# A change to a kernel

A Trainium2 kernel in raw Bass. Each change is traced through the code before it is run; then its result is given, and at the end why.

## The inputs

From the reference program:

~~~python
D_MODEL = 1024
BATCH = 1
SEQ = 256
DEPTH = 1
N_META = 16
CHUNK = 128
META_PAD = (-N_META) % CHUNK
RET_HEADS = 8
RET_DK = 64
RET_DV = 128
RET_QK_W = RET_HEADS * RET_DK
RET_V_W = RET_HEADS * RET_DV
MLA_HEADS = 8
MLA_Q_RANK = 384
MLA_KV_RANK = 256
MLA_NOPE = 64
MLA_ROPE = 32
MLA_DV = 64
MLA_QK = MLA_NOPE + MLA_ROPE
D_FF = ((-(-8 * D_MODEL // 3) + 255) // 256) * 256
ROPE_BASE = 10000.0
RMS_EPS = 1e-6
GN_EPS = 1e-5
SPLIT_SIZES = (RET_QK_W, RET_QK_W, RET_V_W, RET_V_W, MLA_Q_RANK, MLA_KV_RANK, MLA_ROPE, D_MODEL, D_MODEL)
SPLIT_IDX = tuple(int(s) for s in np.cumsum(SPLIT_SIZES)[:-1])
D_IN = int(sum(SPLIT_SIZES))
DEPTH_2 = 2
N_EVEN = (DEPTH_2 + 1) // 2
N_ODD = DEPTH_2 // 2
MIX_W = D_MODEL
A_WIDTH = MIX_W // 2
A_GROUPS = 8
A_GDIM = A_WIDTH // A_GROUPS
B_WIDTH = MIX_W // 2
B_HEADS = 8
B_HDIM = B_WIDTH // B_HEADS
QBLOCK = 128
C_HEADS = 4
C_V = MIX_W // C_HEADS
C_QK = C_V // 2
C_CHUNK = 128
CONV_W = 4
D_FF_2 = 4 * D_MODEL
EPS = 1e-6
def setup_inputs(seed=0):
    out = dict(first_inputs(seed))
    for name, value in second_inputs(seed + 1).items():
        if name != "x":
            out[name + "_2"] = value
    return out
def setup_inputs(seed=0):
    import zlib
    import numpy as np
    out = dict(_drawn_inputs(seed))
    spreads = {}
    factors = {'norm_mix_w': 2.985,
     'ret_gn_w': 6.405,
     'mla_q_norm_w': 8.0,
     'mla_kv_norm_w': 8.0,
     'norm_ffn_w': 3.245,
     'sg_ln_g_2': 3.972,
     'sg_ln_b_2': 8.0,
     'sb_q_norm_g_2': 5.48,
     'sb_k_norm_g_2': 5.459,
     'od_conv_b_2': 8.0,
     'od_i_b_2': 64.0,
     'od_out_norm_g_2': 3.643}
    for name, (base, spread) in spreads.items():
        noise = np.random.default_rng([zlib.crc32(name.encode()), seed]).standard_normal(out[name].shape)
        drawn = base * np.exp(spread * noise) if base else spread * noise
        out[name] = jnp.asarray(drawn.astype(out[name].dtype))
    for name, factor in factors.items():
        out[name] = (out[name] * factor).astype(out[name].dtype)
    return out
~~~

## The kernel

This version passes the check below. Parts that the changes do not touch are left out, as marked.

~~~python
from contextlib import ExitStack
import concourse.bass as bass
from concourse import mybir
F32 = mybir.dt.float32
F32R = mybir.dt.float32r
ALU = mybir.AluOpType
ACT = mybir.ActivationFunctionType
AX_X = mybir.AxisListType.X
P = 128
D = 1024
KT = D // P
S = 256
META = 16
L = S + META
HEADS = 8
D_FF, D_MLP = 2816, 4096
W_CHUNK = 2048
RING = 4
AHEAD = 2
EPS, GN_EPS = 1e-6, 1e-5
KEY_BLOCKS = [(0, 128), (128, 128), (256, 16)]
CONST_COLS = {}
_at = 0
for _name, _w in (("ident", 128), ("ones", 128), ("ones_half", 128), ("neg_tri", 128), ("neg_ones", 128),
                  ("rot_ret", 128), ("rot_mla", 96), ("cos_ret", L), ("sin_ret", L), ("cos_mla", L),
                  ("sin_mla", L), ("rel", 3 * S)):
    CONST_COLS[_name] = (_at, _w)
    _at += _w
N_CONST = _at
LATE_COLS = {}
_at = 0
# ... lines 32 to 34 left out
N_LATE = _at
PAR_COLS = {}
# ... lines 37 to 42 left out
N_PAR = _at
REGION = {"f1": 3200, "f2": 2176, "f3": 2112, "f4": 2112, "f5": 2048, "f6": 2304}
class Lane:
    def __init__(self, engine, sems, step):
        self.engine, self.sems, self.step = engine, sems, step
        self.base, self.here, self.i, self.per = {}, {}, None, {}
    def value(self, name):
        v = self.base.get(name, 0) + self.here.get(name, 0)
        return v if self.i is None or not self.per.get(name) else self.i * self.per[name] + v
    def post(self, ins, name):
        ins.then_inc(self.sems[name], 1)
        self.here[name] = self.here.get(name, 0) + 1
        self.engine.wait_ge(self.sems[name], self.value(name))
    def run(self, ins):
        self.post(ins, self.step)
    def enter(self, i, per):
        self.flush()
        self.i, self.per = i, per
    def leave(self, turns):
        assert self.here == {k: v for k, v in self.per.items() if v}, (self.here, self.per)
        for k, v in self.per.items():
            self.base[k] = self.base.get(k, 0) + v * turns
        self.here, self.i, self.per = {}, None, {}
    def flush(self):
        for k, v in self.here.items():
            self.base[k] = self.base.get(k, 0) + v
        self.here = {}
class Sems(dict):
    def __init__(self, make):
        super().__init__()
        self.make = make
    def __missing__(self, name):
        self[name] = self.make(name)
        return self[name]
def at(f, n, i):
    return f(n) if i is None else i * (f(n + RING) - f(n)) + f(n)
def plan_chunks(w):
    chunks, index = [], {}
    def add(name, *parts):
        index[name] = len(chunks)
        chunks.append(parts)
    def cols(ap, c0, width, kt=KT):
        v = ap.rearrange("(k p) n -> p k n", p=P)
        return (lambda m: v[:, :, c0:c0 + width]), kt, width
    def stripe(name, ap, c0, n, width=256, kt=KT):
        for j in range(n):
            add(f"{name}{j}", cols(ap, c0 + j * width, width, kt))
    w_in = w["w_in"][0]
    stripe("rq", w_in, 0, 2)
    stripe("rk", w_in, 512, 2)
    stripe("rv", w_in, 1024, 4)
    add("c0", cols(w_in, 3072, 256))
    add("c1", cols(w_in, 3328, 256))
    add("c2", cols(w_in, 3584, 160))
    stripe("rg", w_in, 2048, 4)
    stripe("gm", w_in, 4768, 4)
    stripe("uq", w["w_uq"][0], 0, 2, 384, 3)
    add("ukv", cols(w["w_uk"][0], 0, 512, 2), cols(w["w_uv"][0], 0, 512, 2))
    stripe("ro", w["w_ret_out"][0], 0, 4)
    stripe("gr", w_in, 3744, 4)
    stripe("mo", w["w_mla_out"][0], 0, 2, 512, 4)
    stripe("wo", w["w_o"][0], 0, 4)
    def hidden_stream(tag, n, up, down):
        for k in range(n):
            add(f"{tag}A{k}", *up(k))
            if k >= 1:
                add(f"{tag}B{k - 1}", *down(k - 1))
        add(f"{tag}B{n - 1}", *down(n - 1))
    def up_cols(ap, width):
        v = ap.rearrange("(k p) n -> p k n", p=P)
        return lambda k: ((lambda c: v[:, :, bass.ds(c * width, width)]), KT, width, k)
    def down_rows(ap, kt):
        v = ap.rearrange("(b k p) n -> b p k n", p=P, k=kt)
        return lambda k: ((lambda c: v[bass.ds(c, 1)].rearrange("b p k n -> (b p) k n")), kt, D, k)
    gate, upp = up_cols(w["w_ffn_gate"][0], 128), up_cols(w["w_ffn_up"][0], 128)
    half = w["w_ffn_down"][0]
    ffn_down = down_rows(half, 1)
    hidden_stream("ffn", D_FF // P, lambda k: (gate(k), upp(k)), lambda k: (ffn_down(k),))
    ev = w["ev_w_in_2"][0]
    stripe("sq", ev, 1024, 2)
    stripe("sk", ev, 1536, 2)
    stripe("sv", ev, 2048, 2)
    stripe("za", ev, 0, 4)
    stripe("eo", w["ev_w_out_2"][0], 0, 4)
    m1, m2 = up_cols(w["mlp_w1_2"][0], 256), down_rows(w["mlp_w2_2"][0], 2)
    hidden_stream("m0", D_MLP // 256, lambda k: (m1(k),), lambda k: (m2(k),))
    od = w["od_w_in_2"][0]
    add("gates", cols(od, 3072, 8))
    stripe("qk", od, 0, 4)
    stripe("ov", od, 1024, 4)
    stripe("og", od, 2048, 4)
    stripe("oo", w["od_w_out_2"][0], 0, 4)
    n1, n2 = up_cols(w["mlp_w1_2"][1], 256), down_rows(w["mlp_w2_2"][1], 2)
    hidden_stream("m1", D_MLP // 256, lambda k: (n1(k),), lambda k: (n2(k),))
    return chunks, index
def build(nc, w, params, consts, late, ln_gb, out):
    chunks, index = plan_chunks(w)
    landed, total = [], [0] * RING
    for n, parts in enumerate(chunks):
        total[n % RING] += 16 * len(parts)
        landed.append(total[n % RING])
    def width_of(n):
        return sum(p[1] * p[2] for p in chunks[n])
    with ExitStack() as ctx:
        def sb(name, shape, dt=F32):
            return ctx.enter_context(nc.sbuf_tensor(name, shape, dt))
        sems = Sems(lambda name: ctx.enter_context(nc.semaphore(name)))
        raw = sb("raw", [P, RING, W_CHUNK])
        whi = sb("whi", [P, RING, W_CHUNK], F32R)
        wlo = sb("wlo", [P, RING, W_CHUNK], F32R)
        x_all = sb("x_all", [P, KT, L])
        x2 = x_all[:, :, META:L]
# ... lines 155 to 162 left out
        proj = ctx.enter_context(nc.psum_tensor("proj", [P, 4, 512], F32))
        aux = ctx.enter_context(nc.psum_tensor("aux", [P, 4, 512], F32))
        def C(name):
            a, n = CONST_COLS[name]
            return cst[:, a:a + n]
        def V(name, j=0):
            a, _ = PAR_COLS[name]
            return par[:, a + j:a + j + 1]
        late_at = CONST_COLS["rot_ret"][0]
        def LC(name):
            a, n = LATE_COLS[name]
            return cst[:, late_at + a:late_at + a + n]
        def f(name, a, *dims):
            n = 1
            for d in dims:
                n *= d
            ap = reg[name][:, a:a + n]
            if len(dims) == 1:
                return ap
            if len(dims) == 2:
                return ap.rearrange("p (a b) -> p a b", a=dims[0])
            return ap.rearrange("p (a b c) -> p a b c", a=dims[0], b=dims[1])
        def W(part, n, off, kt, cols):
            t = (whi, wlo)[part]
            return t[:, n % RING, off:off + kt * cols].rearrange("p (k n) -> p k n", k=kt)
        def bc(ap, n):
            return ap[:, None, :].to_broadcast([ap.shape[0], n, ap.shape[1]])
# ... lines 190 to 199 left out
        preq, prek = f("f4", 0, 4, S), f("f4", 4 * S, 4, L)
        q_ret, k_ret = f("f3", 0, 4, S), f("f3", 4 * S, 4, L)
        rv_feat = f("f2", 0, 8, L)
        rv_tok = f("f1", 0, 3, D)
# ... lines 204 to 211 left out
        th_m = f("f5", 0, 8, S)
        q_all, q_pre = f("f1", 0, 8, S), f("f3", 0, 8, S)
        k_all = f("f2", 0, 8, L)
        v_feat = f("f6", 0, 4, L)
        v_tok = f("f4", 0, 3, 512)
        prob = f("f1", 2048, 2, 2, L)
        pt = f("f6", 0, 3, S)
        yr = f("f3", 0, 8, S)
        def o_mla(a):
            return f("f6", 768 + a * S, S) if a < 3 else f("f6", 1536, S)
        block = ctx.enter_context(nc.Block())
        FFN = dict(tag="ffn", n=D_FF // P, kt=1, k0=0)
        M0 = dict(tag="m0", n=D_MLP // 256, kt=2, k0=D_FF // P)
        M1 = dict(tag="m1", n=D_MLP // 256, kt=2, k0=D_FF // P + D_MLP // 256)
        loop_first = {d["tag"]: index[d["tag"] + "A0"] for d in (FFN, M0, M1)}
        in_loop = set()
        for d in (FFN, M0, M1):
            in_loop |= set(range(loop_first[d["tag"]], loop_first[d["tag"]] + 2 * d["n"]))
        order = {n: j for j, n in enumerate(m for m in range(len(chunks)) if m not in in_loop)}
        def ckv_split(a, k):
            flat = v[:, a, 3:8, :].rearrange("p k t -> p (k t)")
            return flat[:, k * L:(k + 1) * L]
        @block.sync
        def _(sp):
            def load(n, i=None):
                if n >= RING:
                    sp.wait_ge(sems["lo_ready"], at(lambda m: m - RING + 1, n, i))
                off = 0
                for part in chunks[n]:
                    src, kt, width = part[:3]
                    c = None if len(part) < 4 else (part[3] if i is None else i * 2 + part[3])
                    dst = raw[:, n % RING, off:off + kt * width].rearrange("p (k n) -> p k n", k=kt)
                    sp.dma_start(dst, src(c)).then_inc(sems[f"raw_landed{n % RING}"], 16)
                    off += kt * width
            x, meta = w["x"][0], w["meta_tokens"]
            sp.dma_start(cst[:, 0:P], consts[:, 0:P]).then_inc(sems["ident_in"], 16)
            sp.dma_start(x_tok[0:META, 0, :], meta).then_inc(sems["x_in"], 16)
            sp.dma_start(x_tok[META:P, 0, :], x[0:P - META, :]).then_inc(sems["x_in"], 16)
            sp.dma_start(x_tok[:, 1, :], x[P - META:2 * P - META, :]).then_inc(sems["x_in"], 16)
            sp.dma_start(x_tok[0:META, 2, :], x[S - META:S, :]).then_inc(sems["x_in"], 16)
            sp.dma_start(par[:, :], params).then_inc(sems["par_in"], 16)
            load(0)
            sp.dma_start(cst[:, P:N_CONST], consts[:, P:N_CONST]).then_inc(sems["const_in"], 16)
            def stream(d):
                g = loop_first[d["tag"]]
                for n in range(g, g + 3):
                    load(n)
                turns = (d["n"] - 2) // 2
                with sp.Fori(0, turns) as i:
                    for j in range(4):
                        load(g + 3 + j, i)
                load(g + 2 * d["n"] - 1)
            n = 1
            for d, tag in ((FFN, "ffn"), (M0, "m0"), (M1, "m1")):
                while n < loop_first[tag]:
                    load(n)
                    n += 1
                if tag == "ffn":
                    sp.wait_ge(sems["q_mla_roped"], 1)
                    sp.dma_start(cst[:, late_at:late_at + N_LATE], late).then_inc(sems["late_in"], 16)
                stream(d)
                n += 2 * d["n"]
                if tag == "ffn":
                    sp.wait_ge(sems["merged"], 1)
                    sp.dma_start(f("f6", 0, 8, P), w["sg_w_2"][0].rearrange("g t s -> t g s")).then_inc(sems["sg_in"], 16)
                    sp.dma_start(f("f6", 1024, 2, 512), ln_gb).then_inc(sems["sg_in"], 16)
            for j in range(4):
                c, b = j // 2 * 512, j % 2
                sp.wait_ge(sems["out_ready"], j + 1)
                sp.dma_start(out[0, b * P:(b + 1) * P, c:c + 512], f("f4", 512 * j, 512)).then_inc(sems["stored"], 16)
            sp.wait_ge(sems["stored"], 64)
        @block.tensor
        def _(pe):
            mm = nc.tensor.matmul
            def split_mm(o, w_of, x_of, kt, first=True, last=True, skip=False, gate=None):
                ins = None
                for k in range(kt):
                    if gate:
                        gate(k)
                    for j, (a, b) in enumerate(((0, 0), (0, 1), (1, 0))):
                        ins = mm(o, w_of(a, k), x_of(b, k), start=first and k == 0 and j == 0,
                                 stop=last and k == kt - 1 and j == 2, skip_group_check=skip)
                return ins
            def read_out(name):
                pe.wait_ge(sems["proj_free"], order[index[name]] + 1)
            def begin(n):
                pe.wait_ge(sems["lo_ready"], n + 1)
                m = order[n]
                if m >= 2:
                    pe.wait_ge(sems["proj_free"], m - 1)
                return m, 2 * (m % 2)
            def finish(ins):
                ins.then_inc(sems["chunk_used"], 1)
            def by_pair(norm_no):
                def gate(k):
                    if k % 2 == 0:
                        pe.wait_ge(sems["u_ready"], 4 * norm_no + k // 2 + 1)
                return gate
            def project(name, blocks=2, src=u, t0=0, t=L, kt=KT, width=256, m=P, step=P, off=0, gate=None):
                n = index[name]
                _, b = begin(n)
                for j in range(blocks):
                    ins = split_mm(proj[0:m, b + j, 0:t],
                                   lambda a, k: W(a, n, off, kt, width)[:, k, j * step:j * step + m],
                                   lambda a, k: src[:, a, k, t0:t0 + t], kt, gate=gate if j == 0 else None)
                finish(ins)
            def project_tokens(name, width=256, gate=None):
                n = index[name]
                _, b = begin(n)
                for j in range(2):
                    ins = split_mm(proj[:, b + j, 0:width],
                                   lambda a, k: u[:, a, k, META + j * P:META + (j + 1) * P],
                                   lambda a, k: W(a, n, 0, KT, width)[:, k, :], KT, gate=gate if j == 0 else None)
                finish(ins)
            def sum_squares(tokens, norm_no, per_token=False, second=False):
                pe.wait_ge(sems["sq_ready"], 4 * norm_no + 4)
                for e, squares in enumerate((sq_of(tokens), f("f3", 0, KT, S)) if second else (sq_of(tokens),)):
                    for k in range(KT):
                        ins = mm(aux[:, e, 0:tokens], C("ones"), squares[:, k, :], start=k == 0, stop=k == KT - 1)
                    if per_token:
                        for b in range(2):
                            for k in range(KT):
                                ins = mm(aux[:, 2, 2 * e + b:2 * e + b + 1], squares[:, k, b * P:(b + 1) * P], C("ones")[:, 0:1],
                                         start=k == 0, stop=k == KT - 1)
                ins.then_inc(sems["sumsq"], 1)
            def sq_of(tokens):
                return sq if tokens == L else f("f2", 0, KT, S)
            pe.wait_ge(sems["ident_in"], 16)
            pe.wait_ge(sems["x_in"], 64)
            for k in range(KT):
                bank = (proj if k < 4 else aux)[:, k % 4, :]
                for b, (t, m) in enumerate(KEY_BLOCKS):
                    ins = nc.tensor.transpose(bank[:, t:t + m], x_tok[0:m, b, k * P:(k + 1) * P], C("ident")[0:m, 0:m])
                ins.then_inc(sems["x_turned"], 1)
            pe.wait_ge(sems["x_ready"], 2)
            project("rq0", t0=META, t=S, gate=by_pair(0))
            pe.wait_ge(sems["const_in"], 16)
            pe.wait_ge(sems["x_ready"], KT)
            sum_squares(L, 0)
            project("rq1", t0=META, t=S)
            project("rk0")
            read_out("rq1")
            pe.wait_ge(sems["rms_ready"], 1)
            for j in range(2):
                ins = mm(aux[:, j, :], C("rot_ret"), preq[:, 2 * j:2 * j + 2, :], start=True, stop=True)
            ins.then_inc(sems["q_rotated"], 1)
            project("rk1")
            project("rv0")
            read_out("rk1")
            pe.wait_ge(sems["q_roped"], 1)
            for j in range(4):
# ... lines 363 to 367 left out
            project("c0", t0=META, t=S)
            for b, (t, m) in enumerate(KEY_BLOCKS):
                for hh in range(2):
                    j = 2 * b + hh
# ... lines 372 to 386 left out
            def ret_scores(h):
                b, p0 = 2 * (h % 2), 64 * (h % 2)
                if h >= 2:
                    pe.wait_ge(sems["o_ready"], h - 1)
                for j, (t, m) in enumerate(KEY_BLOCKS):
                    o = aux[:, b, j * S:(j + 1) * S] if j < 2 else aux[0:m, b + 1, 0:S]
                    ins = mm(o, k_ret[p0:p0 + 64, h // 2, t:t + m], q_ret[p0:p0 + 64, h // 2, :], start=True, stop=True)
                ins.then_inc(sems["ret_scores"], 1)
            def ret_values(h):
                pe.wait_ge(sems["sd_ready"], h + 1)
                for j, (t, m) in enumerate(KEY_BLOCKS):
                    ins = mm(aux[:, 2 * (h % 2) + 1, S:2 * S], rv_tok[0:m, j, h * P:(h + 1) * P], sd[0:m, h % 2, j, :],
                             start=j == 0, stop=j == 2)
                ins.then_inc(sems["ret_out"], 1)
# ... lines 401 to 419 left out
            def query_chunk(j):
                n = index[f"uq{j}"]
                _, b = begin(n)
                for q in range(4):
                    ins = split_mm(proj[0:96, b + q // 2, (q % 2) * S:(q % 2 + 1) * S],
                                   lambda a, k: W(a, n, 0, 3, 384)[:, k, 96 * q:96 * q + 96],
                                   lambda a, k: v[:, a, k, :], 3)
                finish(ins)
# ... lines 428 to 461 left out
            def mla_scores(h):
                if h:
                    pe.wait_ge(sems["mla_exp"], h)
                for b in range(2):
                    ins = mm(aux[:, b, 0:L], q_all[0:96, h, b * P:(b + 1) * P], k_all[0:96, h, :], start=True, stop=True)
                ins.then_inc(sems["mla_scores"], 1)
            def mla_turn(h):
                pe.wait_ge(sems["prob_ready"], h + 1)
                if h:
                    pe.wait_ge(sems["o_mla_ready"], h)
                for j, (t, m) in enumerate(KEY_BLOCKS):
                    for b in range(2):
                        o = aux[:, 2, j * S + b * P:j * S + (b + 1) * P] if j < 2 else aux[0:m, 3, b * P:(b + 1) * P]
                        ins = nc.tensor.transpose(o, prob[:, h % 2, b, t:t + m], C("ident"))
                ins.then_inc(sems["prob_turned"], 1)
            def mla_values(h):
                pe.wait_ge(sems["pt_ready"], h + 1)
                p0 = 64 * (h % 2)
                for j, (t, m) in enumerate(KEY_BLOCKS):
                    ins = mm(aux[p0:p0 + 64, 3, S:2 * S], v_tok[0:m, j, 64 * h:64 * h + 64], pt[0:m, j, :],
                             start=j == 0, stop=j == 2)
                ins.then_inc(sems["mla_out"], 1)
            mla_scores(0)
            for h in range(HEADS):
# ... lines 486 to 488 left out
                if h < 4:
                    if h == 0:
                        pe.wait_ge(sems["y_ret_ready"], 1)
                    project(f"ro{h}", src=v, t=S)
                else:
                    project(f"gr{h - 4}", t0=META, t=S)
# ... lines 495 to 505 left out
            for c in range(4):
                project(f"wo{c}", src=v, t=S)
            def hidden_layer(d, norm_no):
                tag, n_h, kt, k0 = d["tag"], d["n"], d["kt"], d["k0"]
                g = loop_first[tag]
                def up(n, k, i=None, gate=None):
                    pe.wait_ge(sems["lo_ready"], at(lambda m: m + 1, n, i))
                    if k0 + k >= 2:
                        pe.wait_ge(sems["hidden_val"], k0 + k - 1 if i is None else i * 2 + (k0 + k - 1))
                    for j in range(2):
                        first_gate = gate if j == 0 else None
                        if tag == "ffn":
                            ins = split_mm(proj[:, 2 * (k % 2) + j, 0:S], lambda a, q: W(a, n, 1024 * j, KT, P)[:, q, :],
                                           lambda a, q: u[:, a, q, META:L], KT, gate=first_gate)
                        else:
                            ins = split_mm(proj[:, 2 * (k % 2) + j, 0:S], lambda a, q: W(a, n, 0, KT, 256)[:, q, j * P:(j + 1) * P],
                                           lambda a, q: u[:, a, q, META:L], KT, gate=first_gate)
                    finish(ins)
                def down(n, k, i=None, first=False, last=False):
                    pe.wait_ge(sems["lo_ready"], at(lambda m: m + 1, n, i))
                    pe.wait_ge(sems["hidden_ready"], k0 + k + 1 if i is None else i * 2 + (k0 + k + 1))
                    for q in range(kt):
                        for j in range(8):
                            ins = None
                            for s, (a, b) in enumerate(((0, 0), (0, 1), (1, 0))):
                                ins = mm(aux[:, j // 2, (j % 2) * S:(j % 2 + 1) * S],
                                         W(a, n, 0, kt, D)[:, q, j * P:(j + 1) * P], v[:, b, 2 * (k % 2) + q, :],
                                         start=first and q == 0 and s == 0 and j % 2 == 0,
                                         stop=last and q == kt - 1 and s == 2, skip_group_check=True)
                            if last and q == kt - 1 and j in (1, 3, 5):
                                ins.then_inc(sems["down_bank"], 1)
                    finish(ins)
                pe.wait_ge(sems["proj_free"], order[g - 1] if order[g - 1] % 2 else order[g - 1] + 1)
                up(g, 0, gate=by_pair(norm_no))
                sum_squares(S, norm_no)
                pe.wait_ge(sems["proj_free"], order[g - 1] + 1)
                up(g + 1, 1)
                pe.wait_ge(sems["rms_ready"], norm_no + 1)
                down(g + 2, 0, first=True)
                with pe.Fori(0, (n_h - 2) // 2) as i:
                    up(g + 3, 2, i)
                    down(g + 4, 1, i)
                    up(g + 5, 3, i)
                    down(g + 6, 2, i)
                down(g + 2 * n_h - 1, n_h - 1, last=True)
            hidden_layer(FFN, 1)
            pe.wait_ge(sems["hidden_val"], M0["k0"])
            project("sq0", t0=META, t=S, gate=by_pair(2))
            sum_squares(S, 2, per_token=True, second=True)
            for name in ("sq1", "sk0", "sk1"):
                project(name, t0=META, t=S)
            pe.wait_ge(sems["rms_ready"], 3)
            for j in range(2):
                pe.wait_ge(sems["sb_sq_ready"], j + 1)
                for q in range(2):
                    ins = mm(aux[:, 2 * j + q, :], C("ones_half"), f("f1", 0, 4, S)[:, 2 * q:2 * q + 2, :] if j == 0
                             else f("f1", 1024, 4, S)[:, 2 * q:2 * q + 2, :], start=True, stop=True)
                ins.then_inc(sems["sb_sumsq"], 1)
            project_tokens("sv0")
            project_tokens("sv1")
            pe.wait_ge(sems["sg_in"], 32)
# ... lines 567 to 570 left out
            pe.wait_ge(sems["sg_t_ready"], 1)
            sb_q, sb_k, sb_v = f("f3", 0, 4, S), f("f3", 1024, 4, S), f("f5", 0, 2, 512)
            def sb_scores(a):
                if a:
                    pe.wait_ge(sems["sb_out_ready"], a)
                for e in range(2):
                    p0 = 64 * e
                    mm(aux[:, e, 0:S], sb_k[p0:p0 + 64, a, 0:P], sb_q[p0:p0 + 64, a, :], start=True, stop=True)
                    ins = mm(aux[:, e, S:S + P], sb_k[p0:p0 + 64, a, P:S], sb_q[p0:p0 + 64, a, P:S], start=True, stop=True)
                ins.then_inc(sems["sb_scores"], 1)
            def sb_suffix(a):
                pe.wait_ge(sems["sb_soft"], a + 1)
                soft = f("f2", 768, 2, 384)
                for e in range(2):
                    mm(aux[:, 2 + e, 0:S], C("neg_tri"), soft[:, e, 0:S], start=True, stop=False, skip_group_check=True)
                    mm(aux[:, 2 + e, P:S], C("neg_ones"), soft[:, e, S:S + P], start=False, stop=True, skip_group_check=True)
                    ins = mm(aux[:, 2 + e, S:S + P], C("neg_tri"), soft[:, e, S:S + P], start=True, stop=True)
                ins.then_inc(sems["sb_suffix"], 1)
            def sb_values(a):
                pe.wait_ge(sems["sb_attn"], a + 1)
                attn = f("f2", 768, 2, 384)
                for e in range(2):
                    h = 2 * a + e
                    o = aux[64 * e:64 * e + 64, 0, :]
                    mm(o[:, 0:S], sb_v[:, 0, 64 * h:64 * h + 64], attn[:, e, 0:S], start=True, stop=False, skip_group_check=True)
                    ins = mm(o[:, P:S], sb_v[:, 1, 64 * h:64 * h + 64], attn[:, e, S:S + P], start=False, stop=True,
                             skip_group_check=True)
                ins.then_inc(sems["sb_out"], 1)
            read_out("sv1")
# ... lines 600 to 613 left out
            ya = f("f1", 2048, 2, 512)
            for q in range(4):
                for b in range(2):
                    ins = nc.tensor.transpose(aux[:, 2 + q // 2, (q % 2) * S + b * P:(q % 2) * S + (b + 1) * P],
                                              ya[:, b, q * P:(q + 1) * P], C("ident"))
            ins.then_inc(sems["ya_turned"], 1)
            pe.wait_ge(sems["y_even_ready"], 1)
            for c in range(4):
                project(f"eo{c}", src=v, t=S)
            hidden_layer(M0, 3)
            pe.wait_ge(sems["hidden_val"], M1["k0"])
            project_tokens("gates", 8, gate=by_pair(4))
            sum_squares(S, 4, per_token=True)
            project("qk0", t0=META, t=S)
            pe.wait_ge(sems["gates_ready"], 1)
            for j in range(2):
                for b in range(2):
                    ins = nc.tensor.transpose(aux[0:4, 1 + j, b * P:(b + 1) * P], gat[:, 8 * b + 4 * j:8 * b + 4 * j + 4], C("ident"))
            ins.then_inc(sems["gates_turned"], 1)
            project("qk1", t0=META, t=S)
            rows = f("f6", 1536, 3, S)
            pe.wait_ge(sems["rows_ready"], 1)
            for b in range(2):
                ins = nc.tensor.transpose(aux[:, 0, 4 * b:4 * b + 4], rows[0:4, 0, b * P:(b + 1) * P], C("ident")[0:4, 0:4])
            ins.then_inc(sems["a_turned"], 1)
            project("qk2", t0=META, t=S)
# ... lines 640 to 644 left out
            pe.wait_ge(sems["a_cols_ready"], 1)
            oqk = f("f3", 0, 8, S)
            ov = f("f5", 0, 2, D)
            osd = f("f6", 384, 384)
            oh = f("f1", 0, 8, S)
            for h in range(4):
# ... lines 651 to 654 left out
                pick = LC("pick_head")[0:4, h * P:(h + 1) * P]
                mm(aux[:, 1, 0:S], pick, rows[0:4, 1, :], start=True, stop=True)
                mm(aux[:, 1, S:2 * S], pick, rows[0:4, 2, :], start=True, stop=True).then_inc(sems["o_scores"], 1)
                project(f"og{h}", t0=META, t=S)
                pe.wait_ge(sems["osd_ready"], h + 1)
                mm(aux[:, 2, 0:S], C("ones"), osd[:, 0:S], start=True, stop=False, skip_group_check=True)
                mm(aux[:, 2, P:S], C("ones"), osd[:, S:S + P], start=False, stop=True,
                   skip_group_check=True).then_inc(sems["o_den"], 1)
                for j in range(2):
                    c = 256 * h + 128 * j
                    mm(aux[:, 3, j * S:(j + 1) * S], ov[:, 0, c:c + P], osd[:, 0:S], start=True, stop=False, skip_group_check=True)
                    ins = mm(aux[:, 3, j * S + P:(j + 1) * S], ov[:, 1, c:c + P], osd[:, S:S + P], start=False, stop=True,
                             skip_group_check=True)
                ins.then_inc(sems["o_num"], 1)
            pe.wait_ge(sems["oh_sq_ready"], 1)
            osq = f("f2", 0, 8, S)
            for h in range(4):
                for j in range(2):
                    ins = mm(aux[:, h, 0:S], C("ones"), osq[:, 2 * h + j, :], start=j == 0, stop=j == 1)
            ins.then_inc(sems["oh_sumsq"], 1)
            pe.wait_ge(sems["y_odd_ready"], 1)
# ... lines 676 to 688 left out
        def _(eng):
            act = nc.scalar.activation
            A = Lane(eng, sems, "act_step")
            done = [0]
            def split(n, i=None):
                eng.wait_ge(sems[f"raw_landed{n % RING}"], at(lambda m: landed[m], n, i))
                if n >= RING:
                    eng.wait_ge(sems["chunk_used"], at(lambda m: m - RING + 1, n, i))
                wd = width_of(n)
                A.post(act(whi[:, n % RING, 0:wd], raw[:, n % RING, 0:wd], ACT.Copy), "hi_ready")
            def pump(n):
                while done[0] <= min(n + AHEAD, len(chunks) - 1):
                    split(done[0])
                    done[0] += 1
            def root(src, dst, scale, eps_ap, name):
                A.post(act(dst, src, ACT.Sqrt, bias=eps_ap, scale=scale), name)
            def read_out(name):
                eng.wait_ge(sems["proj_free"], order[index[name]] + 1)
# ... lines 707 to 716 left out
            A.post(act(small[:, 4:20], par[:, PAR_COLS["decay_f"][0]:PAR_COLS["decay_f"][0] + 16], ACT.Exp), "lg_ready")
            eng.wait_ge(sems["sumsq"], 1)
            root(aux[:, 0, 0:L], r_all[:, 0, :], 1.0 / D, eps, "root_ready")
            for name in ("rq0", "rq1", "rk0", "rk1", "rv0", "rv1", "rv2", "rv3", "c0", "c1", "c2"):
# ... lines 721 to 754 left out
            def soft(h):
                eng.wait_ge(sems["neg_max"], h + 1)
                for b in range(2):
                    ins = act(prob[:, h % 2, b, :], aux[:, b, 0:L], ACT.Exp, bias=nb[:, b:b + 1], scale=96.0 ** -0.5,
                              accum_out=sums[:, b:b + 1])
                    if b == 0:
                        A.run(ins)
                A.post(ins, "mla_exp")
# ... lines 763 to 778 left out
            A.post(act(v[:, 0, :, :], yr, ACT.Copy, scale=0.5), "merged_hi")
            def norm(source, gain, norm_no, per_token=False, second=False):
                for c in range(4):
                    if isinstance(source, str):
# ... lines 783 to 796 left out
                    A.post(ins, "sq_ready")
                eng.wait_ge(sems["sumsq"], norm_no + 1)
                if per_token:
                    A.run(act(r_tok, aux[:, 2, 0:2], ACT.Sqrt, bias=eps, scale=1.0 / D))
                root(aux[:, 0, 0:S], r_all[:, 0, 0:S], 1.0 / D, eps, "root_ready")
            def hidden_layer(d):
                tag, n_h, k0 = d["tag"], d["n"], d["k0"]
                g = loop_first[tag]
                def step(n, k, i=None):
                    if i is None:
                        pump(n)
                    else:
                        split(n + AHEAD, i)
                    if k is None:
                        return
                    kk = (lambda c: k0 + k + c if i is None else i * 2 + (k0 + k + c))
                    def buffer_free():
                        if k >= 1:
                            eng.wait_ge(sems["chunk_used"], at(lambda m: m, g + 2 * k - 1, i))
                    if tag == "ffn":
                        eng.wait_ge(sems["ffn_gate_scaled"], kk(1))
                        A.post(act(proj[:, 2 * (k % 2), 0:S], f("f1", 0, S), ACT.Tanh, scale=0.5), "ffn_gate_tanh")
                        eng.wait_ge(sems["hidden_val"], kk(1))
                        buffer_free()
                        A.post(act(v[:, 0, 2 * (k % 2), :], f("f1", 256, S), ACT.Copy), "hidden_hi")
                    else:
                        eng.wait_ge(sems["hidden_val"], kk(1))
                        buffer_free()
                        A.post(act(v[:, 0, 2 * (k % 2):2 * (k % 2) + 2, :], f("f1", 512, 2, S), ACT.Copy), "hidden_hi")
                step(g, 0)
                turns = (n_h - 2) // 2
                with eng.Fori(0, turns) as i:
                    A.enter(i, {"hi_ready": 4, "hidden_hi": 2, "ffn_gate_tanh": 2 if tag == "ffn" else 0})
                    step(g + 1, 1, i)
                    step(g + 2, None, i)
                    step(g + 3, 2, i)
                    step(g + 4, None, i)
                A.leave(turns)
                done[0] += 4 * turns
                step(g + 2 * n_h - 3, n_h - 1)
                pump(g + 2 * n_h - 2)
                pump(g + 2 * n_h - 1)
# ... lines 839 to 916 left out
        def _(eng):
            ve = nc.vector
            B = Lane(eng, sems, "dve_step")
            done = [0]
            free = [0]
            def tt(o, a, b, op):
                return ve.tensor_tensor(o, a, b, op)
            def stt(o, a, s, b, op0, op1):
                return ve.scalar_tensor_tensor(out=o, in0=a, scalar=s, in1=b, op0=op0, op1=op1)
            def ts(o, a, s, op, s2=None, op2=None):
                return ve.tensor_scalar(o, a, s, s2, op) if op2 is None else ve.tensor_scalar(o, a, s, s2, op, op2)
            def split(n, i=None):
                eng.wait_ge(sems["hi_ready"], at(lambda m: m + 1, n, i))
                wd = width_of(n)
                s = n % RING
                B.post(tt(wlo[:, s, 0:wd], raw[:, s, 0:wd], whi[:, s, 0:wd].bitcast(F32), ALU.subtract), "lo_ready")
            def pump(n):
                while done[0] <= min(n + AHEAD, len(chunks) - 1):
                    split(done[0])
                    done[0] += 1
            def arrive(name):
                n = index[name]
                pump(n)
                eng.wait_ge(sems["chunk_used"], n + 1)
                return 2 * (order[n] % 2)
            def freed(ins):
                B.post(ins, "proj_free")
            def hi32(ap):
                return ap.bitcast(F32)
# ... lines 946 to 952 left out
            eng.wait_ge(sems["par_in"], 16)
            def lo_pair(c, gain, norm_no, x=x2, t0=META):
                for k in (2 * c, 2 * c + 1):
                    eng.wait_ge(sems["u_hi"], 8 * norm_no + k + 1)
                    ins = stt(u[:, 1, k, t0:L], x[:, k, :], gain(k), hi32(u[:, 0, k, t0:L]), ALU.mult, ALU.subtract)
                    if k % 2 == 0:
                        B.run(ins)
                B.post(ins, "u_ready")
# ... lines 961 to 1023 left out
            def decay_arg(h):
                B.run(ts(dec[:, 0:2, :], rel[:, 0:2, :], lgf[:, h:h + 1], ALU.mult))
                B.run(ts(dec[0:META, 2, :], rel[0:META, 2, :], lgf[0:META, h:h + 1], ALU.mult))
                B.run(stt(dec[:, 0:2, :], rel[:, 0:2, :], lgb[:, h:h + 1], dec[:, 0:2, :], ALU.mult, ALU.min))
                B.post(stt(dec[0:META, 2, :], rel[0:META, 2, :], lgb[0:META, h:h + 1], dec[0:META, 2, :], ALU.mult, ALU.min), "dec_arg")
# ... lines 1029 to 1050 left out
            def query_part(j):
                pb = arrive(f"uq{j}")
                src = proj[0:96, pb:pb + 2, :].rearrange("p a (b t) -> p (a b) t", b=2)
                freed(tt(q_pre[0:96, 4 * j:4 * j + 4, :], src, bc(r_all[0:96, 1, 0:S], 4), ALU.mult))
# ... lines 1055 to 1094 left out
            def soft_max(h):
                eng.wait_ge(sems["mla_scores"], h + 1)
                B.run(ve.reduce_max(mx, aux[:, 0:2, 0:L], AX_X))
                B.post(ts(nb, mx, -(96.0 ** -0.5), ALU.mult), "neg_max")
                eng.wait_ge(sems["mla_exp"], h + 1)
                B.run(ve.reciprocal(rs, sums))
                for b in range(2):
                    ins = ts(prob[:, h % 2, b, :], prob[:, h % 2, b, :], rs[:, b:b + 1], ALU.mult)
                    if b == 0:
                        B.run(ins)
                B.post(ins, "prob_ready")
# ... lines 1106 to 1130 left out
            for c in range(2):
                b = arrive(f"mo{c}")
                t = th_m[:, 4 * c:4 * c + 4, :]
                freed(stt(t, t, 1.0, proj[:, b:b + 2, :].rearrange("p a (b t) -> p (a b) t", b=2), ALU.add, ALU.mult))
            B.post(tt(yr, yr, th_m, ALU.add), "merged")
            eng.wait_ge(sems["merged_hi"], 1)
            B.post(stt(v[:, 1, :, :], yr, 0.5, hi32(v[:, 0, :, :]), ALU.mult, ALU.subtract), "merged_ready")
            def add_blocks(name, gain, norm_no):
                for c in range(4):
                    b = arrive(f"{name}{c}")
                    t = x2[:, 2 * c:2 * c + 2, :]
                    freed(tt(t, t, proj[:, b:b + 2, 0:S], ALU.add))
                    if c:
                        lo_pair(c - 1, gain, norm_no)
                lo_pair(3, gain, norm_no)
            rms = r_all[:, 0, 0:S]
            def norm_scale(norm_no, per_token=False):
                eng.wait_ge(sems["root_ready"], norm_no + 3)
                if per_token:
                    B.run(ve.reciprocal(r_tok, r_tok))
                B.post(ve.reciprocal(rms, rms), "rms_ready")
            def hidden_layer(d, no, gain=None, norm_no=None):
                tag, n_h, k0 = d["tag"], d["n"], d["k0"]
                g = loop_first[tag]
                def step(n, k, i=None):
                    if i is None:
                        pump(n)
                    else:
                        split(n + AHEAD, i)
                    if k is None:
                        return
                    kk = (lambda c: k0 + k + c if i is None else i * 2 + (k0 + k + c))
                    eng.wait_ge(sems["chunk_used"], at(lambda m: m + 1, n, i))
                    b, slot = 2 * (k % 2), 2 * (k % 2)
                    if tag == "ffn":
                        g0, hid = f("f1", 0, S), f("f1", 256, S)
                        B.post(tt(g0, proj[:, b, 0:S], rms, ALU.mult), "ffn_gate_scaled")
                        eng.wait_ge(sems["ffn_gate_tanh"], kk(1))
                        B.run(stt(g0, proj[:, b, 0:S], 1.0, g0, ALU.add, ALU.mult))
                        B.post(tt(hid, g0, proj[:, b + 1, 0:S], ALU.mult), "hidden_val")
                        eng.wait_ge(sems["hidden_hi"], kk(1))
                        B.post(tt(v[:, 1, slot, :], hid, hi32(v[:, 0, slot, :]), ALU.subtract), "hidden_ready")
                    else:
                        rl, hid = f("f1", 0, 2, S), f("f1", 512, 2, S)
                        B.run(ts(rl, proj[:, b:b + 2, 0:S], 0.0, ALU.max))
                        B.post(tt(hid, rl, rl, ALU.mult), "hidden_val")
                        eng.wait_ge(sems["hidden_hi"], kk(1))
                        B.post(tt(v[:, 1, slot:slot + 2, :], hid, hi32(v[:, 0, slot:slot + 2, :]), ALU.subtract), "hidden_ready")
                step(g, 0)
                turns = (n_h - 2) // 2
                with eng.Fori(0, turns) as i:
                    B.enter(i, {"lo_ready": 4, "hidden_val": 2, "hidden_ready": 2, "dve_step": 2,
                                "ffn_gate_scaled": 2 if tag == "ffn" else 0})
                    step(g + 1, 1, i)
                    step(g + 2, None, i)
                    step(g + 3, 2, i)
                    step(g + 4, None, i)
                B.leave(turns)
                done[0] += 4 * turns
                step(g + 2 * n_h - 3, n_h - 1)
                pump(g + 2 * n_h - 2)
                pump(g + 2 * n_h - 1)
                if tag != "ffn":
                    B.run(tt(rms, rms, rms, ALU.mult))
                for c in range(4):
                    if c < 3:
                        eng.wait_ge(sems["down_bank"], 3 * no + c + 1)
                    else:
                        eng.wait_ge(sems["chunk_used"], g + 2 * n_h)
                    t = f("f1", 512 * (c % 2), 2, S)
                    B.run(stt(t, auxh[:, 2 * c:2 * c + 2, :], 0.5 if tag == "ffn" else 1.0, bc(rms, 2), ALU.mult, ALU.mult))
                    pair = x2[:, 2 * c:2 * c + 2, :]
                    B.post(tt(pair, pair, t, ALU.add), "final_ready" if tag == "m1" else "x_new")
                    if gain and c:
                        lo_pair(c - 1, gain, norm_no)
                if gain:
                    lo_pair(3, gain, norm_no)
# ... lines 1208 to 1240 left out
            B.post(ins, "sb_qk_ready")
            def per_token(name, dst, width=256):
                b = arrive(name)
                for j in range(2):
                    ins = ts(dst(j), proj[:, b + j, 0:width], r_tok[:, j:j + 1], ALU.mult)
                    if j == 0:
                        B.run(ins)
                freed(ins)
# ... lines 1249 to 1325 left out
            def conv(c):
                for k in range(KT // 4 * c, KT // 4 * (c + 1)):
                    o = conv_out[:, k, :]
                    B.run(ts(o, conv_in[:, k, 0:S], V("conv_w", k), ALU.mult, V("conv_b", k), ALU.add))
                    for q in range(1, 4):
                        ins = stt(o, conv_in[:, k, q:q + S], V("conv_w", 8 * q + k), o, ALU.mult, ALU.add)
                        if q < 3 or k < KT - 1:
                            B.run(ins)
                return ins
# ... lines 1335 to 1381 left out
def host_constants():
    import numpy as np
    def rope(half, rows):
        inv = np.float32(10000.0) ** (-np.arange(half, dtype=np.float32) / np.float32(half))
        ang = np.arange(L, dtype=np.float32)[None, :] * inv[rows % half][:, None]
        return np.cos(ang), np.sin(ang)
    def rotation(size, starts, half):
        m = np.zeros((P, size), np.float32)
        for s in starts:
            for j in range(half):
                m[s + half + j, s + j] = -1.0
                m[s + j, s + half + j] = 1.0
        return m
# ... lines 1395 to 1402 left out
    parts = {"ident": np.eye(P), "ones": one, "ones_half": half_block, "neg_tri": -np.tril(one), "neg_ones": -one,
             "rot_ret": rotation(P, (0, 64), 32), "rot_mla": rotation(96, (64,), 16), "cos_ret": cr, "sin_ret": sr,
             "cos_mla": cos_m, "sin_mla": sin_m, "rel": rel.reshape(P, 3 * S)}
# ... lines 1406 to 1413 left out
def packed_vectors(a):
    import numpy as np
    def col(x):
        return np.reshape(x, (-1, P)).T
    def rows(x):
        return np.broadcast_to(np.reshape(x, (1, -1)), (P, np.size(x)))
    parts = {"norm_mix": col(a["norm_mix_w"]), "gn": col(a["ret_gn_w"]), "q_norm": col(a["mla_q_norm_w"]),
# ... lines 1421 to 1423 left out
             "sb_q": col(np.tile(np.ravel(a["sb_q_norm_g_2"]), 2)), "sb_k": col(np.tile(np.ravel(a["sb_k_norm_g_2"]), 2)),
# ... lines 1425 to 1429 left out
_WHOLE = ["x", "meta_tokens", "w_in", "w_ret_out", "w_uq", "w_uk", "w_uv", "w_mla_out", "w_o", "w_ffn_gate", "w_ffn_up",
          "w_ffn_down", "mlp_w1_2", "mlp_w2_2", "ev_w_in_2", "ev_w_out_2", "sg_w_2", "od_w_in_2", "od_w_out_2"]
def kernel(**inputs):
# ... lines 1433 to 1439 left out
    def give(name, a):
        a = _np.ascontiguousarray(a)
        arrays[f"in_{name}_dram"] = a
        return nc.dram_tensor(f"in_{name}_dram", a.shape, _mybir.dt.from_np(a.dtype), kind="ExternalInput").ap()
# ... lines 1444 to 1448 left out
    out = nc.dram_tensor("out_0_dram", (1, S, D), _mybir.dt.float32, kind="ExternalOutput").ap()
# ... lines 1450 to 1453 left out
~~~

## The check

Each version is built for the chip and then run in the instruction-level simulator with its race detector on. The run must end, and the outputs must be finite and agree with the reference within bounds. A version can fail by a data race, a semaphore race, a deadlock, NaN or inf, wrong values, a read of memory that it has not written, or a refusal by the build. The simulator fills memory that was never written with NaN and refuses most reads of bytes that still belong to an earlier tile.

## Change 1, to the kernel above

~~~diff
--- before.py
+++ after.py
@@ -16,7 +16,7 @@
 D_FF, D_MLP = 2816, 4096
 W_CHUNK = 2048
 RING = 4
-AHEAD = 2
+AHEAD = 3
 EPS, GN_EPS = 1e-6, 1e-5
 KEY_BLOCKS = [(0, 128), (128, 128), (256, 16)]
 CONST_COLS = {}
@@ -251,6 +251,7 @@
             sp.dma_start(x_tok[0:META, 2, :], x[S - META:S, :]).then_inc(sems["x_in"], 16)
             sp.dma_start(par[:, :], params).then_inc(sems["par_in"], 16)
             load(0)
+            load(1)
             sp.dma_start(cst[:, P:N_CONST], consts[:, P:N_CONST]).then_inc(sems["const_in"], 16)
             def stream(d):
                 g = loop_first[d["tag"]]
@@ -261,7 +262,7 @@
                     for j in range(4):
                         load(g + 3 + j, i)
                 load(g + 2 * d["n"] - 1)
-            n = 1
+            n = 2
             for d, tag in ((FFN, "ffn"), (M0, "m0"), (M1, "m1")):
                 while n < loop_first[tag]:
                     load(n)
@@ -305,6 +306,8 @@
             def by_pair(norm_no):
                 def gate(k):
                     if k % 2 == 0:
+                        if norm_no and k:
+                            square_pair(k // 2 - 1, norm_no)
                         pe.wait_ge(sems["u_ready"], 4 * norm_no + k // 2 + 1)
                 return gate
             def project(name, blocks=2, src=u, t0=0, t=L, kt=KT, width=256, m=P, step=P, off=0, gate=None):
@@ -323,12 +326,19 @@
                                    lambda a, k: u[:, a, k, META + j * P:META + (j + 1) * P],
                                    lambda a, k: W(a, n, 0, KT, width)[:, k, :], KT, gate=gate if j == 0 else None)
                 finish(ins)
-            def sum_squares(tokens, norm_no, per_token=False, second=False):
-                pe.wait_ge(sems["sq_ready"], 4 * norm_no + 4)
-                for e, squares in enumerate((sq_of(tokens), f("f3", 0, KT, S)) if second else (sq_of(tokens),)):
+            def square_pair(c, norm_no, tokens=S):
+                pe.wait_ge(sems["sq_ready"], 4 * norm_no + c + 1)
+                for k in (2 * c, 2 * c + 1):
+                    ins = mm(aux[:, 0, 0:tokens], C("ones"), sq_of(tokens)[:, k, :], start=k == 0, stop=k == KT - 1,
+                             skip_group_check=True)
+                return ins
+            def sum_squares(norm_no, per_token=False, second=False):
+                ins = square_pair(3, norm_no)
+                if second:
                     for k in range(KT):
-                        ins = mm(aux[:, e, 0:tokens], C("ones"), squares[:, k, :], start=k == 0, stop=k == KT - 1)
-                    if per_token:
+                        ins = mm(aux[:, 1, 0:S], C("ones"), f("f3", 0, KT, S)[:, k, :], start=k == 0, stop=k == KT - 1)
+                if per_token:
+                    for e, squares in enumerate((sq_of(S), f("f3", 0, KT, S)) if second else (sq_of(S),)):
                         for b in range(2):
                             for k in range(KT):
                                 ins = mm(aux[:, 2, 2 * e + b:2 * e + b + 1], squares[:, k, b * P:(b + 1) * P], C("ones")[:, 0:1],
@@ -347,7 +357,9 @@
             project("rq0", t0=META, t=S, gate=by_pair(0))
             pe.wait_ge(sems["const_in"], 16)
             pe.wait_ge(sems["x_ready"], KT)
-            sum_squares(L, 0)
+            for c in range(4):
+                ins = square_pair(c, 0, L)
+            ins.then_inc(sems["sumsq"], 1)
             project("rq1", t0=META, t=S)
             project("rk0")
             read_out("rq1")
@@ -537,7 +549,7 @@
                     finish(ins)
                 pe.wait_ge(sems["proj_free"], order[g - 1] if order[g - 1] % 2 else order[g - 1] + 1)
                 up(g, 0, gate=by_pair(norm_no))
-                sum_squares(S, norm_no)
+                sum_squares(norm_no)
                 pe.wait_ge(sems["proj_free"], order[g - 1] + 1)
                 up(g + 1, 1)
                 pe.wait_ge(sems["rms_ready"], norm_no + 1)
@@ -551,7 +563,7 @@
             hidden_layer(FFN, 1)
             pe.wait_ge(sems["hidden_val"], M0["k0"])
             project("sq0", t0=META, t=S, gate=by_pair(2))
-            sum_squares(S, 2, per_token=True, second=True)
+            sum_squares(2, per_token=True, second=True)
             for name in ("sq1", "sk0", "sk1"):
                 project(name, t0=META, t=S)
             pe.wait_ge(sems["rms_ready"], 3)
@@ -623,7 +635,7 @@
             hidden_layer(M0, 3)
             pe.wait_ge(sems["hidden_val"], M1["k0"])
             project_tokens("gates", 8, gate=by_pair(4))
-            sum_squares(S, 4, per_token=True)
+            sum_squares(4, per_token=True)
             project("qk0", t0=META, t=S)
             pe.wait_ge(sems["gates_ready"], 1)
             for j in range(2):
@@ -1140,9 +1152,7 @@
                     b = arrive(f"{name}{c}")
                     t = x2[:, 2 * c:2 * c + 2, :]
                     freed(tt(t, t, proj[:, b:b + 2, 0:S], ALU.add))
-                    if c:
-                        lo_pair(c - 1, gain, norm_no)
-                lo_pair(3, gain, norm_no)
+                    lo_pair(c, gain, norm_no)
             rms = r_all[:, 0, 0:S]
             def norm_scale(norm_no, per_token=False):
                 eng.wait_ge(sems["root_ready"], norm_no + 3)
~~~

### Trace

1. Hunks in order.
 - `AHEAD = 3`: ACT and DVE `pump` and the in-loop `split(n + AHEAD, i)` reach three chunks ahead in the four-slot ring `raw`/`whi`/`wlo`, touching `raw_landed0..3`, `hi_ready`, `lo_ready` and `chunk_used`.
 - SP: `load(1)` moves before the constants, and `n = 2` starts the static loads.
 - `by_pair`: the gate now calls `square_pair(k // 2 - 1, norm_no)` for norms after the first, writing `aux` bank 0 between the matmuls into `proj`.
 - `sum_squares` is divided: `square_pair` fills bank 0 pair by pair, and the rest uses banks 1 and 2.
 - Norm 0: four calls of `square_pair(c, 0, L)`, then the `sumsq` increment.
 - Three call sites lose the token argument.
 - `add_blocks`: `lo_pair(c, ...)` directly after `freed`, no longer one block late.

2. Ring distance in static code. `pump(n)` splits up to chunk n+3, and `split(n+3)` waits for `chunk_used` at n+3-4+1 = n, so chunks 0 to n-1 must be used. Does PE's use of chunk n-1 need work that DVE or ACT does after pump(n)? `begin` for static index m waits for `proj_free` m-1, so chunk n-1 needs chunk n-3 freed, which DVE did before it arrived at n. DVE's split(n+3) waits only for `hi_ready` n+4. The slot of n+3 is that of n-1, which is used up by then. SP's `load(n+3)` waits for `lo_ready` at n. Nothing circular appears in the printed static code.

3. Start: pump(0) covers chunks 0 to 3. SP issues `load(0)`, `load(1)`, the constants, then chunks 2 and 3, each with n below `RING` and so without a wait. `n = 2` skips exactly the chunk already loaded. No load is lost or doubled.

4. Hidden loops, FFN, with g = `loop_first["ffn"]`, n_h = 22 and turns = 10. `hidden_stream` adds A0, A1, B0, A2, B1, and so on. Offset 0 is A0, odd offset 2k-1 is A_k, and even offset 2k+2 is B_k. A21 has offset 41, B20 has 42, and the closing `add(f"{tag}B{n - 1}", *down(n - 1))` puts B21 at 43. So the last odd offset holds a B chunk and breaks the alternation. An FFN A chunk has two parts (`gate(k), upp(k)`), 32 increments and width 2048; a B chunk has one part, 16 increments and width 1024.

5. Which offsets do the in-loop splits cover? `step(g, 0)` runs `pump(g)`, which ends with chunk g+3. The loop's steps at g+1, g+2, g+3 and g+4 now split g+4, g+5, g+6 and g+7, plus 4i. First trip, i=0: offsets 4 (B1), 5 (A3), 6 (B2), 7 (A4). Trip i=5: 24 (B11), 25 (A13), 26 (B12), 27 (A14). Last trip, i=9: 40 (B19), 41 (A21), 42 (B20), 43 (B21). The fourth split treats offset 43 as the A class of g+7. With a distance of two, the last in-loop split was g+6+36 = g+42, and g+43 was done by the static pump.

6. What does that split wait for? The line is `eng.wait_ge(sems[f"raw_landed{n % RING}"], at(lambda m: landed[m], n, i))` with n = g+7, i = 9. By `at`, the value is 9·(landed[g+11] − landed[g+7]) + landed[g+7]. Offset 11 is A6 with two DMAs, so the difference is 32 and the target is landed[g+7] + 288. In fact the slot gets offsets 11, 15, ..., 39 (A6 to A20), eight chunks of 32 = 256, then offset 43 (B21) with 16. After B21 has landed, the semaphore stands at landed[g+7] + 272, 16 short of the target.

7. Could a later DMA in the same slot supply the missing 16? The next chunk there is g+47. SP's `load(g+47)` first executes `sp.wait_ge(sems["lo_ready"], ...)` at g+44, that is, the `lo_ready` of chunk g+43. That comes from DVE's split of g+43, which waits for `hi_ready` g+44, posted by the very ACT split that is blocked. SP's loads of g+44 to g+46 go to the other three slots' semaphores. The cycle is ACT on `raw_landed`, SP on `lo_ready`, DVE on `hi_ready`. SP's DMAs to `f6` raise `sg_in` and do not help.

8. Do the loads arrive as counted? SP loads g to g+2 statically, 40 in the loop with `load(g + 3 + j, i)` (offsets 3 to 42), and `load(g + 2 * d["n"] - 1)` = g+43 statically with its one real part. So 16 is what the slot receives. The trip's other waits are reachable: `chunk_used` for g+43 needs g+39 (A20), which PE has used. The landing semaphore is the only unmet wait.

9. The MLP loops: n_h = 16, turns = 7, last in-loop split g+7+24 = g+31, again the closing B. There A is one part of 8·256 = 2048 and B one part of 2·1024 = 2048, so count and width agree. The fault is confined to the FFN.

10. Do the other hunks fail earlier? `square_pair` opens bank 0 with `start=k == 0` while `proj` groups are open in other banks. The Trainium skill on PSUM says that the first matmul's flag clears bits over its own 2 KiB bank only, so the `proj` sums keep theirs. The interleaving is harmless for accumulation.

11. Bank 0 against readers before norm 1: `square_pair(0, 1)` waits for `sq_ready` 5, posted by ACT after its `soft` passes, in queue order with each posted through a Lane wait; DVE's `reduce_max` of those scores comes before `neg_max`, which `soft` waits for. For norm 2, `sq_ready` 9 should depend on `x_new`, which DVE posts after reading `aux` bank 0 as `auxh` pair 0; pair 1 lies in bank 1, so pair squares do not meet that read. The wait inside ACT's `norm` is left out.

12. Counts: gates at k = 2, 4, 6 make pairs 0, 1, 2 and `sum_squares` makes pair 3, with `stop` at k = 7. The increment of `sumsq` is still one per norm. `lo_pair(c)` waits for `u_hi` of the pair that `freed` has just released; the ACT side of this is left out, but nothing printed makes it need a later DVE action.

13. Weighing: the printed lines give a wait that no increment can meet, on the FFN loop's last trip, on every schedule. The wrong width of 2048 for B21 would matter only after it. Nothing certain comes earlier. The forecast is a hang in the FFN loop, with ACT at the split of its last chunk.

Verdict before the run: it deadlocks (chance of passing: 3 in 100).

### Result

The version deadlocked.

~~~text
DeadlockException: Deadlock detected!
simulate(): machine quiescent with 6 timeline(s) still parked — deadlock:
  Core 0: SP waits for DVE, DVE waits for ACT, ACT waits for SP.
  The program has branches, so an instruction said to be still to come may never run.
  Core 0: SP is stuck at I-201 (DMACopy, kernel.py:244): lo_ready (Sem108) is 79 and must be >= 80. DVE I-7384 (TensorTensor, kernel.py:935) adds 1 on each pass of its loop, and DVE is stuck in that loop at I-7435; 50 more instructions would add to it.
  Core 0: DVE is stuck at I-7435 (TensorTensor, kernel.py:935): hi_ready (Sem193) is 79 and must be >= 80. ACT I-5945 (Activation, kernel.py:710) adds 1 on each pass of its loop, and ACT is stuck in that loop at I-5995; 50 more instructions would add to it.
  Core 0: ACT is stuck at I-5995 (RegisterAlu, just before kernel.py:710): raw_landed3 (Sem107) is 480 and must be >= 496. SP I-201 (DMACopy, kernel.py:244) would add 16, but SP is stuck at it; 10 more instructions would add to it.
  Core 0: PL is stuck at I-8381 (EventSemaphore): barrier_Pool_Activation_PE_DVE_SP_gather (Sem96) is 0 and must be >= 4. SP I-8378 (Drain, just after kernel.py:282) would add 1, but comes 73 instructions after I-201, where SP is stuck; 3 more instructions would add to it.
  Core 0: PE is stuck at I-2792 (EventSemaphore, just before kernel.py:543): lo_ready (Sem108) is 79 and must be >= 80. DVE I-7384 (TensorTensor, kernel.py:935) adds 1 on each pass of its loop, and DVE is stuck in that loop at I-7435; 50 more instructions would add to it.
~~~

## Trying a fix

Steps 5 to 7 found it: `loop_first["ffn"]` is 36, so offset 43 is chunk 79, slot 3. ACT's `raw_landed3` stands at 480 against 496, while `hi_ready` and `lo_ready` stay at 79 against 80. The last trip's splits need static `landed` and `width_of` values.

~~~diff
--- before.py
+++ after.py
@@ -837,5 +837,5 @@
                         A.post(act(v[:, 0, 2 * (k % 2):2 * (k % 2) + 2, :], f("f1", 512, 2, S), ACT.Copy), "hidden_hi")
                 step(g, 0)
-                turns = (n_h - 2) // 2
+                turns = (n_h - 2) // 2 - 1
                 with eng.Fori(0, turns) as i:
                     A.enter(i, {"hi_ready": 4, "hidden_hi": 2, "ffn_gate_tanh": 2 if tag == "ffn" else 0})
@@ -846,4 +846,9 @@
                 A.leave(turns)
                 done[0] += 4 * turns
+                tail = g + 4 * turns
+                step(tail + 1, 2 * turns + 1)
+                step(tail + 2, None)
+                step(tail + 3, 2 * turns + 2)
+                step(tail + 4, None)
                 step(g + 2 * n_h - 3, n_h - 1)
                 pump(g + 2 * n_h - 2)
@@ -1188,5 +1193,5 @@
                         B.post(tt(v[:, 1, slot:slot + 2, :], hid, hi32(v[:, 0, slot:slot + 2, :]), ALU.subtract), "hidden_ready")
                 step(g, 0)
-                turns = (n_h - 2) // 2
+                turns = (n_h - 2) // 2 - 1
                 with eng.Fori(0, turns) as i:
                     B.enter(i, {"lo_ready": 4, "hidden_val": 2, "hidden_ready": 2, "dve_step": 2,
@@ -1198,4 +1203,9 @@
                 B.leave(turns)
                 done[0] += 4 * turns
+                tail = g + 4 * turns
+                step(tail + 1, 2 * turns + 1)
+                step(tail + 2, None)
+                step(tail + 3, 2 * turns + 2)
+                step(tail + 4, None)
                 step(g + 2 * n_h - 3, n_h - 1)
                 pump(g + 2 * n_h - 2)
~~~

With nine FFN trips in the ACT and DVE loops, the looped splits end at offset 39. The peeled steps run k = 19 and 20, and `pump` splits offsets 40 to 43 with their own `landed` and width, so chunk 79 waits for 480. The Lane counts and `done[0]` continue without a gap. The remaining risk is a fault after the FFN that the hang hid, in the longer ring distance or the interleaved squares; the printed waits show none. Chance of passing: 82 in 100.

The patched version passed the check.

The pass confirms that the static target lets the last trip end, and that nothing the hang hid fails the check; it was not run on a chip. The patch cures the fault and keeps the distance of three. It gives up one looped trip in all three layers, though only the FFN has the fault. "The last trip's splits need static" values is too wide: offsets 40 to 42 fit the linear form, and by the code offset 43 needs only ACT's static `landed` value. No run tested the `square_pair` or `lo_pair` hunks alone.

## Why change 1 failed

The rule comes from the code: `at` extrapolates a semaphore target inside `Fori` linearly, so every trip must bring the same increment for the chunk waited for. At a distance of two, the closing B chunk was left to the static `pump`, which uses its own `landed` value. A chip would hang too, since by the printed code no other increment can arrive (not run).

The trace in hindsight. The forecast was right, and by the true cause. Steps 5 to 7 decided it: 288 and 272 above landed[g+7] = 208 give the message's 496 and 480. The message also bears out step 7's ring of SP, DVE and ACT, and step 8's landing wait as the unmet one on ACT.

Step 13 is false in "wrong width of 2048 for B21 would matter only after it". By the code it would not matter at all: the extra 1024 columns hold A20's old, written data, and `W(a, n, 0, kt, D)` with kt = 1 reads only 1024. The patched version splits 1024 there.

Step 11 and part of step 12 rested on left-out ACT lines. The pass of the patched version, which keeps those hunks, agrees with them.

To carry over. When a prefetch distance inside a hardware loop grows, find which chunk the last trip's furthest split now reaches. Check that its semaphore increments equal those of the chunks from which the loop's linear wait target is formed.
